# A change to a kernel

A Trainium2 kernel in raw Bass. Each change is traced through the code before it is run; then its result is given, and at the end why.

## The inputs

From the reference program:

~~~python
D_MODEL = 1024
BATCH = 1
SEQ = 256
DEPTH = 2
MEM_LEN = 256
EPS = 1e-6
N_A = DEPTH // 2
N_B = DEPTH - N_A
SSM_EXPAND = 2
D_INNER = SSM_EXPAND * D_MODEL
SSM_HEADDIM = 64
SSM_HEADS = D_INNER // SSM_HEADDIM
SSM_GROUPS = 4
SSM_HPG = SSM_HEADS // SSM_GROUPS
D_STATE = 128
D_CONV = 4
SSD_CHUNK = 256
CONV_DIM = D_INNER + 2 * SSM_GROUPS * D_STATE
IN_PROJ_DIM = D_INNER + CONV_DIM + SSM_HEADS
ATT_HEADS = 16
ATT_HEADDIM = D_MODEL // ATT_HEADS
MOBA_BLOCK = 256
MOBA_TOPK = 3
Q_CHUNK = 64
REL_BUCKETS = 32
REL_MAX_DIST = 128
MEM_HEADS = 4
MEM_HEADDIM = D_MODEL // MEM_HEADS
D_FF = -(-8 * D_MODEL // (3 * 256)) * 256
SEQ_ALIGN = 256
kernel_name = 'yoco_ssd_moba_hybrid'
_drawn_inputs = setup_inputs
def setup_inputs(seed: int = 0) -> dict:
    key = jax.random.key(seed)
    ks = jax.random.split(key, 32)
    f32 = jnp.float32
    D = D_MODEL
    def nrm(k, shape, fan_in):
        return jax.random.normal(k, shape, f32) * (fan_in ** -0.5)
    def gain(k, shape):
        return 1.0 + 0.05 * jax.random.normal(k, shape, f32)
    dt0 = jnp.exp(jax.random.uniform(ks[7], (N_A, SSM_HEADS), f32)
                  * (math.log(0.1) - math.log(0.001)) + math.log(0.001))
    dt0 = jnp.maximum(dt0, 1e-4)
    return {
        'x': jax.random.normal(ks[0], (BATCH, SEQ, D), f32),
        'mem': jax.random.normal(ks[1], (BATCH, MEM_LEN, D), f32),
        'mix_pre_g': gain(ks[2], (DEPTH, D)),
        'mix_post_g': gain(ks[3], (DEPTH, D)),
        'ssm_w_in': nrm(ks[4], (N_A, D, IN_PROJ_DIM), D),
        'ssm_conv_w': nrm(ks[5], (N_A, D_CONV, CONV_DIM), D_CONV),
        'ssm_conv_b': 0.01 * jax.random.normal(ks[6], (N_A, CONV_DIM), f32),
        'ssm_dt_bias': dt0 + jnp.log(-jnp.expm1(-dt0)),
        'ssm_a_log': jnp.log(jax.random.uniform(ks[8], (N_A, SSM_HEADS), f32, 1.0, 16.0)),
        'ssm_d': gain(ks[9], (N_A, SSM_HEADS)),
        'ssm_norm_g': gain(ks[10], (N_A, D_INNER)),
        'ssm_w_out': nrm(ks[11], (N_A, D_INNER, D), D_INNER),
        'kv_norm_g': gain(ks[12], (D,)),
        'w_kv': nrm(ks[13], (D, 2 * D), D),
        'moba_w_q': nrm(ks[14], (N_B, D, D), D),
        'moba_w_o': nrm(ks[15], (N_B, D, D), D),
        'rel_bias': 0.5 * jax.random.normal(ks[16], (REL_BUCKETS, ATT_HEADS), f32),
        'mem_norm_g': gain(ks[17], (D,)),
        'mem_pre_g': gain(ks[18], (DEPTH, D)),
        'mem_post_g': gain(ks[19], (DEPTH, D)),
        'mem_w_q': nrm(ks[20], (DEPTH, D, D), D),
        'mem_w_kv': nrm(ks[21], (DEPTH, D, 2 * D), D),
        'mem_w_o': nrm(ks[22], (DEPTH, D, D), D),
        'ffn_pre_g': gain(ks[23], (DEPTH, D)),
        'ffn_post_g': gain(ks[24], (DEPTH, D)),
        'ffn_w_gu': nrm(ks[25], (DEPTH, D, 2 * D_FF), D),
        'ffn_w_down': nrm(ks[26], (DEPTH, D_FF, D), D_FF),
    }
def setup_inputs(seed=0):
    import zlib
    import numpy as np
    out = dict(_drawn_inputs(seed))
    spreads = {}
    factors = {'ssm_conv_b': 4.614}
    for name, (base, spread) in spreads.items():
        noise = np.random.default_rng([zlib.crc32(name.encode()), seed]).standard_normal(out[name].shape)
        drawn = base * np.exp(spread * noise) if base else spread * noise
        out[name] = jnp.asarray(drawn.astype(out[name].dtype))
    for name, factor in factors.items():
        out[name] = (out[name] * factor).astype(out[name].dtype)
    return out
~~~

## The kernel

This version passes the check below. Parts that the changes do not touch are left out, as marked.

~~~python
import math
from contextlib import ExitStack
import concourse.bass as bass
from concourse import mybir
F32, F32R, BF16 = mybir.dt.float32, mybir.dt.float32r, mybir.dt.bfloat16
ALU = mybir.AluOpType
ACT = mybir.ActivationFunctionType
AX = mybir.AxisListType
P = 128
D = 1024
S = 256
ST = S // P
KD = D // P
EPS = 1e-6
DI = 2 * D
SSM_HEADS, SSM_GROUPS, NSTATE, HD = 32, 4, 128, 64
XT = DI // P
CONV = DI + 2 * SSM_GROUPS * NSTATE
CT = CONV // P
GT = XT // SSM_GROUPS
TAPS = 4
DFF = 2816
FT = DFF // P
AH = 16
MH = 4
BUCKETS, MAX_DIST = 32, 128
SLOTS = 4
UNIT = 2048
# ... lines 29 to 37 stand in the diff
PIECES = [
    ("xbc", 0, CONV // TC), ("z", 0, DI // TC), ("k0", 0, D // TC), ("v0", 0, 2), ("w_out", 0, XT // MR), ("v0", 2, 2),
    ("q0", 0, D // TC), ("wo0", 0, KD // MR), ("k1", 0, 2), ("gu0", 0, 2 * DFF // TC), ("down0", 0, FT // MR), ("k1", 2, 2),
    ("mq", 0, D // TC), ("v1", 0, 1), *[(name, i, 1) for name, i in MOBA_UNITS], ("v1", 1, 1), ("mo", 0, KD // MR), ("v1", 2, 2),
    ("q1", 0, D // TC), ("wo1", 0, KD // MR), ("gu1", 0, 2 * DFF // TC), ("down1", 0, FT // MR),
]
HEAD = 4
LAG = 2
WARM = [3, 4]
BLAG = 1
CB_STEP = 2
# ... lines 49 to 80 left out
def program(nc, A, out):
# ... lines 82 to 85 left out
    def unit_source(name, i):
# ... lines 87 to 92 left out
        if name in ("v0", "v1"):
            return row_tiles(A["mem_w_kv"][int(name[1])], 0, KD, D + i * TC, TC)
# ... lines 95 to 102 left out
        if name == "mv":
            return row_tiles(A["w_kv"], 0, KD, D + i * TC, TC)
        w = {"w_out": A["ssm_w_out"][0], "wo0": A["mem_w_o"][0], "wo1": A["mem_w_o"][1], "mo": A["moba_w_o"][0],
             "down0": A["ffn_w_down"][0], "down1": A["ffn_w_down"][1]}[name]
        return row_tiles(w, i * MR, MR, 0, D)
    with ExitStack() as ctx:
        at = [16512]
        def place(name, shape, dtype, offset=None):
            size = math.prod(shape[1:]) * (2 if dtype == BF16 else 4)
            where = at[0] if offset is None else offset
            if offset is None:
                at[0] += -(-size // 32) * 32
            return nc.alloc_sbuf_tensor_at(name, shape, dtype, offset=where)
        def sem(name):
            return ctx.enter_context(nc.semaphore(name))
        hi = place("w_hi", [P, SLOTS, UNIT], F32R)
        raw_at = at[0]
        raw = place("w_raw", [P, SLOTS, UNIT], F32)
        lo = place("w_lo", [P, SLOTS, UNIT], F32R, raw_at)
        x = place("x", [P, ST, D], F32)
        actT = place("actT", [P, KD, 2, S], F32R)
        actT_hi, actT_lo = actT[:, :, 0, :], actT[:, :, 1, :]
        memT_hi = place("memT_hi", [P, KD, S], F32R)
        memT_lo = place("memT_lo", [P, KD, S], F32R)
        at_memK = at[0]
        memK = place("memK", [P, KD, S], F32)
        memV = place("memV", [P, ST, D], F32)
        post_row = place("post_row", [P, D], F32)
        pre_row = place("pre_row", [P, D], F32)
        ntmp = place("ntmp", [P, ST, D], F32)
        const = place("const", [P, C_HOT], F32)
        hot = place("hot", [BUCKETS, S], F32, at_memK + 2048)
        brows = place("brows", [AH, 3 * P], F32, at_memK)
        stats = place("stats", [P, 6, 32], F32)
        gT = place("gT", [P, XT], F32)
        dT = place("dT", [P, XT], F32)
        small = place("small", [P, 8], F32)
        eps_col, one_col = small[:, 0:1], small[:, 1:2]
        phase = -(-at[0] // 128) * 128
        PHASE = 49152
        at[0] = phase + PHASE
        scratch = at[0]
        z = place("z", [P, XT, S], F32, phase)
# ... lines 146 to 150 left out
        dtw = place("dtw", [P, KD, SSM_HEADS], F32, phase + 41472)
        dtw_hi = place("dtw_hi", [P, KD, SSM_HEADS], F32R, phase + 42496)
        dtw_lo = place("dtw_lo", [P, KD, SSM_HEADS], F32R, phase + 43520)
        par_rows = place("par_rows", [P, 2, P], F32, phase + 44544)
        d_pair = place("d_pair", [P, 2], F32, phase + 46080)
        dt_row = place("dt_row", [P, 2, SSM_HEADS], F32, phase + 46112)
        dtc = place("dtc", [P, 8, ST, SSM_HEADS], F32, phase + 46368)
        cbT = place("cbT", [P, 2, CAUS], F32, phase + 40960)
        ysq = place("ysq", [P, 2, S], F32, phase + 44032)
        relb = place("relb", [BUCKETS, AH], F32, phase + 48416)
        mbias = place("mbias", [P, AH, CAUS], F32, phase)
# ... lines 162 to 165 left out
        mV = place("mV", [P, ST, D], F32, phase + 40960)
        qT = place("qT", [P, KD, S], F32, phase)
        hT_hi = place("hT_hi", [P, FT, S], F32R, phase)
        hT_lo = place("hT_lo", [P, FT, S], F32R, phase + FT * S * 4)
        def shared(name, shape, dtype, offset):
            t = place(name, shape, dtype, scratch + offset)
            return t, offset + math.prod(shape[1:]) * (2 if dtype == BF16 else 4)
        conv_acc, o = shared("conv_acc", [P, 2, 2, S], F32, 0)
        xtok, o = shared("xtok", [P, 3, ST, P], F32, 0)
        at_mt = o
        mt, o = shared("mt", [P, 3, 2, CAUS], F32, o)
        first_row, _ = shared("first_row", [P, D], F32, 0)
        ones_row, _ = shared("ones_row", [P, P], F32, 4096)
# ... lines 179 to 187 stand in the diff
        end_ssd = o
        prob, o = shared("prob", [P, 2, ST, S], F32, 0)
        probT, o = shared("probT", [P, 2, ST, S], F32, o)
        mstat, o = shared("mstat", [P, 4, ST * MH], F32, o)
        sc, o2 = shared("sc", [P, 3, 2, CAUS], F32, 0)
        scT, o2 = shared("scT", [P, 2, 2, CAUS], F32, o2)
        bstat, o2 = shared("bstat", [P, 4, ST, AH], F32, o2)
        gate, o3 = shared("gate", [P, 2, 2, S], F32, 0)
        hval, o3 = shared("hval", [P, 2, 2, S], F32, o3)
        top = scratch + max(end_ssd, o, o2, o3)
# ... lines 198 to 218 left out
        x_ready = sem("x_ready")
        u_ready = sem("u_ready")
        turned = sem("turned")
        turn_hi, turn_lo = sem("turn_hi"), sem("turn_lo")
        par_cleared = sem("par_cleared")
        par_turned = sem("par_turned")
        dtw_hi_done, dtw_lo_done = sem("dtw_hi_done"), sem("dtw_lo_done")
        dt_mm, dt_copied, dt_turned = sem("dt_mm"), sem("dt_copied"), sem("dt_turned")
        dt_biased, dt_logged = sem("dt_biased"), sem("dt_logged")
        dt_ready, cum_mm, cum_hi, cum_ready = sem("dt_ready"), sem("cum_mm"), sem("cum_hi"), sem("cum_ready")
# ... lines 229 to 235 stand in the diff
        ysum_added = sem("ysum_added")
        yn_ready, y_hi_done, y_lo_done = sem("yn_ready"), sem("y_hi_done"), sem("y_lo_done")
        a_mm, a_neg, a_exp, a_norm = sem("a_mm"), sem("a_neg"), sem("a_exp"), sem("a_norm")
        a_turned, a_probT, a_out, a_hi, a_lo = sem("a_turned"), sem("a_probT"), sem("a_out"), sem("a_hi"), sem("a_lo")
        b_mm, b_read, b_neg, b_exp, b_norm = sem("b_mm"), sem("b_read"), sem("b_neg"), sem("b_exp"), sem("b_norm")
        b_turned, b_probT, b_out, b_hi, b_lo = sem("b_turned"), sem("b_probT"), sem("b_out"), sem("b_hi"), sem("b_lo")
        bias_loaded = sem("bias_loaded")
        h_hi, h_lo = sem("h_hi"), sem("h_lo")
        head_mm, head_gate, head_up = sem("head_mm"), sem("head_gate"), sem("head_up")
        head_turned, head_hi, head_lo = sem("head_turned"), sem("head_hi"), sem("head_lo")
# ... lines 246 to 270 left out
        def added(k):
            return (GT - 1) * (k // GT) + k % GT
        def every_row(row):
            return bass.AP(row.tensor, row.offset, [[0, P]] + [list(d) for d in row.ap])
        block = ctx.enter_context(nc.Block())
        @block.sync
        def _(sp):
# ... lines 278 to 284 left out
            for t in range(ST):
                sp.dma_start(x[:, t, :], A["x"][0, t * P:(t + 1) * P, :]).then_inc(x_loaded[t], 16)
                if t == 0:
                    sp.dma_start(first_row[0:1, :], TURN_GAIN[0].unsqueeze(0)).then_inc(row_loaded, 16)
            sp.dma_start(const[:, 0:P], A["consts"][:, 0:P]).then_inc(ident_loaded, 16)
# ... lines 290 to 296 left out
            sp.dma_start(const[:, P:C_HOT], A["consts"][:, P:C_HOT]).then_inc(const_loaded, 16)
            for u in range(2, SLOTS):
                load(u)
            sp.dma_start(dtw[:], row_tiles(w_in, 0, KD, DI + CONV, SSM_HEADS)).then_inc(dtw_loaded, 16)
            for u in range(SLOTS, NUNITS):
                load(u)
            for t in range(ST):
                for half in range(2):
                    sp.wait_ge(x_ready, 4 * (len(POST_GAIN) - 1) + 2 * t + half + 1)
                    cols = slice(half * 512, half * 512 + 512)
# ... lines 307 to 309 left out
        def _(pool):
# ... lines 311 to 315 left out
            pool.dma_start(hot[:], A["consts"][0:BUCKETS, C_HOT:C_END]).then_inc(rows_loaded, 16)
            pool.wait_ge(par_loaded, 64)
            d_rows = slice(D_ROW, D_ROW + XT)
            pool.tensor_copy(par_rows[d_rows, 1, :].rearrange("c (e n) -> c e n", e=2), d_pair[d_rows, :].unsqueeze(2).broadcast_to([XT, 2, HD])).then_inc(consts_made, 1)
# ... lines 320 to 326 left out
            for n in range(6):
# ... lines 328 to 331 left out
                if n == 0:
                    for k in range(XT):
                        total, y = ysum[:, k // GT % 2, :], z[:, k, :]
                        pool.wait_ge(y_ready, k + 1)
                        if k % GT == 0:
                            if k >= 2 * GT:
                                pool.wait_ge(ssq_mm, k // GT - 1)
                            pool.tensor_tensor(total, y, y, ALU.mult).then_inc(ysq_ready, 1)
                        else:
                            if k > 2:
                                pool.wait_ge(ysum_added, added(k - 1))
                            pool.tensor_tensor(ysq[:, k % 2, :], y, y, ALU.mult).then_inc(ysq_ready, 1)
# ... lines 344 to 348 left out
                if n == 2:
# ... lines 350 to 352 left out
                    for pair in range(AH // 2):
                        pool.wait_ge(w_used, last_unit("down0") + 1 + pair)
                        heads = slice(2 * pair, 2 * pair + 2)
                        for c0, c, base in ((0, S, 0), (S, P, P)):
                            src = bass.AP(bias_rows.tensor, base + pair * 6 * P, [[1, P], [3 * P, 2], [1, c]])
                            pool.dma_start(mbias[:, heads, c0:c0 + c], src).then_inc(bias_loaded, 16)
        @block.tensor
        def _(pe):
            ident = const[:, C_ID:C_ID + P]
            tri_ones = const[:, C_TRI:C_TRI + S]
            def product(dst, passes, first, last):
                for n, (a, b) in enumerate(passes):
                    ins = pe.matmul(dst, a, b, start=first and n == 0, stop=last and n == len(passes) - 1,
                                    skip_group_check=True)
                return ins
            def t_unit(u, b, act_hi, act_lo, halves=range(2), i=0, per=0):
                slot = u % SLOTS
                pe.wait_ge(w_hi_done, i * per + (u + 1) if per else u + 1)
                for c in halves:
                    for k in range(KD):
                        cols = slice(k * TC + c * P, k * TC + (c + 1) * P)
                        pe.matmul(bank[:, b, c * S:(c + 1) * S], hi[:, slot, cols], act_hi[:, k, :],
                                  start=c == halves[0] and k == 0, stop=False, skip_group_check=True)
                for c in halves:
                    for k in range(KD):
                        cols = slice(k * TC + c * P, k * TC + (c + 1) * P)
                        pe.matmul(bank[:, b, c * S:(c + 1) * S], hi[:, slot, cols], act_lo[:, k, :],
                                  start=False, stop=False, skip_group_check=True)
                pe.wait_ge(w_lo_done, i * per + (u + 1) if per else u + 1)
                for c in halves:
                    for k in range(KD):
                        cols = slice(k * TC + c * P, k * TC + (c + 1) * P)
                        ins = pe.matmul(bank[:, b, c * S:(c + 1) * S], lo[:, slot, cols], act_hi[:, k, :],
                                        start=False, stop=k == KD - 1, skip_group_check=True)
                return ins
            def first_unit():
                for k in range(KD):
                    for c in range(2):
# ... lines 391 to 396 left out
                        cols = slice(k * TC + c * P, k * TC + (c + 1) * P)
                        pe.matmul(bank[:, 0, c * S:(c + 1) * S], hi[:, 0, cols], actT_hi[:, k, :],
                                  start=c == 0 and k == 0, stop=False, skip_group_check=True)
# ... lines 400 to 403 left out
                for k in range(KD):
                    for c in range(2):
                        if c == 0 and k % (KD // 2) == 0:
                            pe.wait_ge(turn_lo, 3 + k // (KD // 2))
                        cols = slice(k * TC + c * P, k * TC + (c + 1) * P)
                        pe.matmul(bank[:, 0, c * S:(c + 1) * S], hi[:, 0, cols], actT_lo[:, k, :],
                                  start=False, stop=False, skip_group_check=True)
                for k in range(KD):
                    for c in range(2):
# ... lines 413 to 416 left out
                        cols = slice(k * TC + c * P, k * TC + (c + 1) * P)
                        ins = pe.matmul(bank[:, 0, c * S:(c + 1) * S], lo[:, 0, cols], actT_hi[:, k, :],
                                        start=False, stop=k == KD - 1, skip_group_check=True)
                return ins
            def pair_unit(u, b, i=0, per=0):
                slot = u % SLOTS
                pe.wait_ge(w_hi_done, i * per + (u + 1) if per else u + 1)
                for c in range(2):
                    for k in range(KD):
                        cols = slice(k * TC + c * P, k * TC + (c + 1) * P)
                        pe.matmul(bank[:, b + c, :], hi[:, slot, cols], actT[:, k].rearrange("p e n -> p (e n)"), start=k == 0, stop=False,
                                  skip_group_check=True)
                pe.wait_ge(w_lo_done, i * per + (u + 1) if per else u + 1)
                for c in range(2):
                    for k in range(KD):
                        cols = slice(k * TC + c * P, k * TC + (c + 1) * P)
                        ins = pe.matmul(bank[:, b + c, S:2 * S], lo[:, slot, cols], actT_hi[:, k, :], start=False, stop=k == KD - 1,
                                        skip_group_check=True)
                return ins
            def v_products(slot, b, act, w, halves, first=False, last=False):
                for t in halves:
                    for k in range(KD):
                        cols = slice(k * TC, (k + 1) * TC)
                        ins = pe.matmul(bank[:, b, t * TC:(t + 1) * TC], act[:, k, t * P:(t + 1) * P], w[:, slot, cols],
                                        start=first and t == halves[0] and k == 0, stop=last and k == KD - 1, skip_group_check=True)
# ... lines 442 to 481 left out
            def m_part(name, act_hi, act_lo, ready, last_y=None):
                n = last_unit(name) - U[(name, 0)] + 1
                def part(i, t, half, r):
                    u, k = U[(name, i)], i * MR + r
                    ah, al = act_hi[:, k, t * P:(t + 1) * P], act_lo[:, k, t * P:(t + 1) * P]
                    cols = slice(r * D + half * 512, r * D + half * 512 + 512)
# ... lines 488 to 511 left out
            def turn(k, name=None, i=0, tokens=range(ST)):
                for t in tokens:
# ... lines 514 to 517 left out
                    for half in range(2):
# ... lines 519 to 522 left out
                        ins.then_inc(turned, 1)
                if name:
                    fill_half(name, i + 1, 1)
            def wo1_products(i, tokens, halves, rows=range(MR)):
                u = U[("wo1", i)]
                for t in tokens:
                    for r in rows:
                        k = i * MR + r
                        ah, al = actT_hi[:, k, t * P:(t + 1) * P], actT_lo[:, k, t * P:(t + 1) * P]
                        for half in halves:
                            cols = slice(r * D + half * 512, r * D + half * 512 + 512)
# ... lines 534 to 551 left out
            def warm(n):
                with pe.Fori(0, n):
                    for _ in range(4):
                        pe.matmul(bank[:, 2, 0:S], cum3[:, 0:P], cum3[:, 0:S], start=True, stop=True, skip_group_check=True)
# ... lines 556 to 563 left out
            def steps():
                pe.wait_ge(dtw_lo_done, 1)
                for k in range(KD):
                    ins = product(bank[0:SSM_HEADS, 6, 0:S],
# ... lines 568 to 570 left out
            def steps_turned():
                pe.wait_ge(dt_copied, 1)
                for t in range(ST):
                    ins = pe.transpose(bank[:, 7, t * SSM_HEADS:(t + 1) * SSM_HEADS], dt_heads[0:SSM_HEADS, t * P:(t + 1) * P],
                                       ident[0:SSM_HEADS, 0:SSM_HEADS])
# ... lines 576 to 588 left out
            def cumulate():
# ... lines 590 to 597 left out
                product(bank[0:3 * SSM_HEADS, 3, 0:S], [(three[0], tri_ones)], True, False)
                product(bank[0:3 * SSM_HEADS, 3, P:S], [(three[1], tri_ones[:, 0:P])], False, True).then_inc(cum_mm, 1)
            for i in range(DI // TC):
                banked("z", i, actT_hi, actT_lo, FREED[V_OF[("xbc", 9)]] if i < 2 else None)
                if i == 0:
                    steps()
# ... lines 604 to 610 left out
                if i == 6:
                    pe.wait_ge(rows_loaded, 64)
                    pe.wait_ge(cum_ready, 1)
# ... lines 614 to 616 left out
            def ssd_y(j):
                g = j // GT
                pe.wait_ge(mt_ready, j + 1)
                if j >= 2:
                    pe.wait_ge(y_ready, j - 1)
                for e in range(2):
                    rows = slice(e * HD, (e + 1) * HD)
                    pe.matmul(bank[rows, 3 + j % 2 * 3, 0:S], xtok[:, j % 3, 0, rows], mt[:, j % 3, e, 0:S],
                              start=True, stop=False, skip_group_check=True)
                    ins = pe.matmul(bank[rows, 3 + j % 2 * 3, P:S], xtok[:, j % 3, 1, rows], mt[:, j % 3, e, S:CAUS],
                                    start=False, stop=True, skip_group_check=True)
                ins.then_inc(y_mm, 1)
            def ssd_ssq(g):
                pe.wait_ge(cb_ready, min(g + 3, SSM_GROUPS))
                if g:
                    pe.wait_ge(rs_ready, g)
                pe.wait_ge(ysum_added, (GT - 1) * (g + 1))
                product(bank[:, 2, 0:S], [(tri_ones[:, P:S], ysum[:, g % 2, :])], True, True).then_inc(ssq_mm, 1)
            def ssd_cb(g):
                Bt, Ct = xbc[:, XT + g, :], xbc[:, XT + SSM_GROUPS + g, :]
                product(bank[:, 2, 0:S], [(Bt[:, 0:P], Ct)], True, True)
                product(bank[:, 2, S:CAUS], [(Bt[:, P:S], Ct[:, P:S])], True, True).then_inc(cb_mm, 1)
            pe.wait_ge(brow_ready, 1)
            ssd_cb(0)
            for j in range(XT + LAG):
                if j < XT:
                    g = j // GT
                    if j:
                        pe.wait_ge(xtok_ready, j)
                    for t in range(ST):
                        ins = pe.transpose(bank[:, 7, t * P:(t + 1) * P], xbc[:, j, t * P:(t + 1) * P], ident)
                    ins.then_inc(xtok_mm, 1)
                    for e in range(2):
                        h = 2 * j + e
                        if h >= 2:
# ... lines 652 to 660 stand in the diff
                            pe.wait_ge(rs_ready, g - 1)
                        ssd_cb(g + 1)
                if j < XT:
                    if j in SSD_FILLS:
                        fill_half(*SSD_FILLS[j])
                if LAG <= j < XT + LAG:
                    ssd_y(j - LAG)
                if j >= XT and j in SSD_FILLS:
                    fill_half(*SSD_FILLS[j])
                if j > LAG + 1 and (j - LAG - 2) % GT == GT - 1:
                    ssd_ssq((j - LAG - 2) // GT)
            def w_out_ready(i):
                if i == 0:
                    pe.wait_ge(xtok_ready, XT)
                if i == 2:
                    ssd_ssq(SSM_GROUPS - 1)
                pe.wait_ge(y_lo_done, i * MR // GT + 1)
            m_part("w_out", y_hi, y_lo, w_out_ready, last_y=lambda: pe.wait_ge(y_ready, XT))
            turn(2, "v0", 2)
            def memory_attention(layer):
                h0 = layer * MH
                query = f"q{layer}"
                def scores(h):
# ... lines 684 to 689 left out
                    for t in range(ST):
                        for kk in range(2):
                            ins = pe.matmul(bank[:, b, t * S:(t + 1) * S], qT[:, 2 * h + kk, t * P:(t + 1) * P],
                                            memK[:, 2 * h + kk, :], start=kk == 0, stop=kk == 1, skip_group_check=True)
                    ins.then_inc(a_mm, 1)
                banked(query, 0, actT_hi, actT_lo)
                for s in range(MH + 2):
# ... lines 697 to 711 left out
                    if s >= 2:
# ... lines 713 to 716 left out
                        for d in range(2):
                            for m in range(ST):
                                c = (2 * h + d) * P
                                ins = pe.matmul(bank[:, 2 + h % 2, d * S:(d + 1) * S], memV[:, m, c:c + P],
                                                probT[:, h % 2, m, :], start=m == 0, stop=m == 1, skip_group_check=True)
# ... lines 722 to 790 left out
            for s in range(pairs + BLAG + 1):
# ... lines 792 to 795 left out
                if s < pairs:
# ... lines 797 to 801 left out
                    for a in range(2):
                        rows = slice(a * HD, (a + 1) * HD)
                        pe.matmul(bank[:, 4 + a, 0:S], mqT[rows, s, P:S], mkT[rows, s, :], start=True, stop=True, skip_group_check=True)
                        ins = pe.matmul(bank[:, 4 + a, S:CAUS], mqT[rows, s, 0:P], mkT[rows, s, 0:P], start=True, stop=True, skip_group_check=True)
# ... lines 806 to 817 left out
                if s > BLAG:
# ... lines 819 to 824 left out
                    for a in range(2):
                        rows = slice(a * HD, (a + 1) * HD)
                        cols = slice((2 * p + a) * HD, (2 * p + a + 1) * HD)
                        pe.matmul(bank[rows, 2 + p % 2, 0:S], mV[:, 0, cols], scT[:, p % 2, a, 0:S], start=True, stop=False, skip_group_check=True)
                        ins = pe.matmul(bank[rows, 2 + p % 2, P:S], mV[:, 1, cols], scT[:, p % 2, a, S:CAUS], start=False, stop=True, skip_group_check=True)
# ... lines 830 to 837 left out
        def _(act):
# ... lines 839 to 844 left out
            def hi_part(u, part):
                assert u == done[0]
                cols = slice(part * UNIT // 2, (part + 1) * UNIT // 2)
# ... lines 848 to 857 left out
            def statistic_halves(c, t, src, *ready):
                first, first_mean = small[:, 2 + t:3 + t], small[:, 4 + t:5 + t]
                for half, (s, count) in enumerate(ready):
                    cols = slice(half * 512, half * 512 + 512)
# ... lines 862 to 865 left out
                    if half == 0:
                        own.mark(act.activation(first_mean, first, ACT.Identity, bias=eps_col, scale=1.0 / D))
                own.wait()
                own.mark(act.activation(stats[:, 1, c:c + 1], stats[:, 0, c:c + 1], ACT.Ln, bias=first_mean, scale=1.0 / D))
                own.wait()
                act.activation(stats[:, 2, c:c + 1], stats[:, 1, c:c + 1], ACT.Exp, scale=-0.5).then_inc(stat_ready, 1)
            def statistic(c, t, src):
                act.activation(ntmp[:, t, :], src, ACT.Square, accum_out=stats[:, 0, c:c + 1]).then_inc(sum_ready, 1)
                act.wait_ge(sum_ready, c + 1)
                own.mark(act.activation(stats[:, 1, c:c + 1], stats[:, 0, c:c + 1], ACT.Ln, bias=eps_col, scale=1.0 / D))
                own.wait()
                act.activation(stats[:, 2, c:c + 1], stats[:, 1, c:c + 1], ACT.Exp, scale=-0.5).then_inc(stat_ready, 1)
            def turn(k, dst, tokens=range(ST)):
                for t in tokens:
                    for half in range(2):
                        act.wait_ge(turned, 4 * k + 2 * t + half + 1)
# ... lines 882 to 956 left out
            for i in range(DI // TC):
                hi_upto(U[("z", i)] + 2)
                if i == 1:
                    act.wait_ge(dt_mm, 1)
                    act.activation(dt_heads[0:SSM_HEADS, :], bank[0:SSM_HEADS, 6, 0:S], ACT.Copy).then_inc(dt_copied, 1)
# ... lines 962 to 980 left out
                if i == 5:
                    act.wait_ge(cum_mm, 1)
                    act.activation(cum3[0:3 * SSM_HEADS, 0:S], bank[0:3 * SSM_HEADS, 3, 0:S], ACT.Copy).then_inc(cum_hi, 1)
            def copy_cb(g):
                act.wait_ge(cb_mm, g + 1)
                act.activation(cbT[:, g % 2, :], bank[:, 2, 0:CAUS], ACT.Copy).then_inc(cb_ready, 1)
            act.preload_act_table_set("natural_log_exp_and_others")
            copy_cb(0)
            for j in range(XT + LAG + 3):
                c = j - LAG
                if j < XT:
                    g = j // GT
# ... lines 993 to 996 left out
                    for h in (2 * j, 2 * j + 1):
                        act.wait_ge(row_mm, h + 1)
                        row, decay = bank[:, 4 + h % 2, :], mt[:, j % 3, h % 2, :]
                        act.activation(decay[:, 0:S], row[:, 0:S], ACT.Exp, bias=dtc[:, 7, 0, h:h + 1])
                        act.activation(decay[:, S:CAUS], row[:, S:CAUS], ACT.Exp, bias=dtc[:, 7, 1, h:h + 1]).then_inc(decay_ready, 1)
                    if j % GT == CB_STEP and g + 1 < SSM_GROUPS:
# ... lines 1003 to 1005 left out
                if c > 1 and c % GT == 1:
                    act.wait_ge(ssq_mm, c // GT)
                    own.mark(act.activation(rs[:, 0, :], bank[:, 2, 0:S], ACT.Ln, bias=eps_col, scale=1.0 / (GT * P)))
                    own.wait()
                    act.activation(rs[:, 1, :], rs[:, 0, :], ACT.Exp, scale=-0.5).then_inc(rs_ready, 1)
                if c > 2 and c % GT == 2:
                    g = c // GT - 1
                    act.wait_ge(yn_ready, g + 1)
                    act.activation(y_hi[:, g * GT:(g + 1) * GT, :], z[:, g * GT:(g + 1) * GT, :], ACT.Copy).then_inc(y_hi_done, 1)
# ... lines 1015 to 1027 left out
            def memory_attention(layer):
                copies(f"q{layer}", 0)
                for s in range(MH + 3):
                    if s + 1 < MH:
                        copies(f"q{layer}", s + 1)
                    if s < MH:
                        n, b = layer * MH + s, 4 + s % 2
                        act.wait_ge(a_neg, n + 1)
                        for t in range(ST):
                            col = 2 * s + t
                            ins = act.activation(prob[:, s % 2, t, :], bank[:, b, t * S:(t + 1) * S], ACT.Exp,
                                                 bias=mstat[:, 1, col:col + 1], scale=(D // MH) ** -0.5,
                                                 accum_out=mstat[:, 2, col:col + 1])
# ... lines 1041 to 1050 left out
            def feed_forward(layer):
# ... lines 1052 to 1083 left out
                if layer:
                    for j in (HEAD, HEAD + 1):
                        unit(j, 0, 0, slice(HEAD, HEAD + 2))
# ... lines 1087 to 1090 left out
                else:
# ... lines 1092 to 1094 left out
                    for j in (20, 21):
                        unit(j, 0, 0, slice(FT - 2, FT))
# ... lines 1097 to 1116 left out
            for s in range(pairs + BLAG + 2):
# ... lines 1118 to 1122 left out
                if s < pairs:
                    act.wait_ge(b_neg, s + 1)
                    for t, c0, c1 in ((1, 0, S), (0, S, CAUS)):
# ... lines 1126 to 1135 left out
                if BLAG <= s < pairs + BLAG:
                    p = s - BLAG
                    act.wait_ge(b_turned, p + 1)
                    act.activation(scT[:, p % 2], bank[:, 6:8, 0:CAUS], ACT.Copy).then_inc(b_probT, 1)
# ... lines 1140 to 1152 left out
        def _(dve):
# ... lines 1154 to 1159 left out
            def lo_part(u, part):
                assert u == done[0]
                cols = slice(part * UNIT // 2, (part + 1) * UNIT // 2)
# ... lines 1163 to 1179 left out
            def inverse_rms(c, gains=None):
# ... lines 1181 to 1184 left out
                if c < 4:
                    own.mark(dve.tensor_scalar(v, total, -0.5 / D, -0.5 * EPS, ALU.mult, ALU.add))
                else:
                    own.mark(dve.tensor_scalar(v0, total0, -0.5 / D, -0.5 * EPS, ALU.mult, ALU.add))
# ... lines 1189 to 1192 left out
                    own.mark(dve.tensor_scalar(v, total, -0.5 / D, v0, ALU.mult, ALU.add))
# ... lines 1194 to 1197 left out
                own.mark(dve.scalar_tensor_tensor(out=step, in0=r, scalar=v, in1=r, op0=ALU.mult, op1=ALU.mult))
                own.wait()
                own.mark(dve.tensor_scalar(result, step, 1.5, r, ALU.add, ALU.mult))
                own.wait()
            def normalise(k, c, t, src, fresh=True):
# ... lines 1203 to 1206 left out
                for half in range(2):
                    cols = slice(half * 512, half * 512 + 512)
                    dve.scalar_tensor_tensor(out=ntmp[:, t, cols], in0=src[:, t, cols], scalar=stats[:, 5, c:c + 1],
                                             in1=pre_row[:, cols] if k else bank[:, half, :], op0=ALU.mult, op1=ALU.mult).then_inc(u_ready, 1)
            def turn(k, dst_hi, dst_lo, tokens=range(ST)):
                for t in tokens:
                    for half in range(2):
                        dve.wait_ge(turn_hi, 4 * k + 2 * t + half + 1)
                        part = (slice(None), slice(half * 4, half * 4 + 4), slice(t * P, (t + 1) * P))
# ... lines 1216 to 1219 left out
            def update(n):
                for t in range(ST):
# ... lines 1222 to 1224 left out
                    def gains(half):
                        cols = slice(half * 512, half * 512 + 512)
                        own.mark(dve.tensor_tensor(ntmp[:, t, cols], bank[:, 4 + 2 * t + half, :], post_row[:, cols], ALU.mult))
# ... lines 1228 to 1233 left out
                    for half in range(2):
                        cols = slice(half * 512, half * 512 + 512)
                        dve.scalar_tensor_tensor(out=x[:, t, cols], in0=ntmp[:, t, cols], scalar=stats[:, 5, c:c + 1],
                                                 in1=x[:, t, cols], op0=ALU.mult, op1=ALU.add).then_inc(x_ready, 1)
# ... lines 1238 to 1252 left out
            own.mark(dve.memset(cum3[:], 0.0))
# ... lines 1254 to 1258 left out
            dve.wait_ge(w_loaded[0], 16)
            dve.tensor_copy(hi[:, 0, 0:UNIT // 2], raw[:, 0, 0:UNIT // 2]).then_inc(first_hi, 1)
            turn(0, actT_hi, actT_lo)
            lo_part(0, 0)
            lo_part(0, 1)
            dve.wait_ge(par_turned, 1)
            dve.tensor_copy(cw[:, 0:TAPS * CT], bank[:, 3, 0:TAPS * CT])
            dve.tensor_copy(cw[:, TAPS * CT:TAPS * CT + CT], bank[:, 3, P:P + CT])
            dve.tensor_copy(gT[:], bank[:, 3, P + G_ROW:P + G_ROW + XT])
# ... lines 1268 to 1276 stand in the diff
            dve.tensor_tensor(sel_bf[:], sel_bf[:], thirds[2], ALU.add)
            def steps_biased():
                dve.wait_ge(dt_turned, 1)
                dve.wait_ge(rows_loaded, 64)
                own.mark(dve.memset(brows[:, S:3 * P], NEG))
                bias_row = dt_row[:, 0:1, :].broadcast_to([P, ST, SSM_HEADS])
                dt_raw = bank[:, 7, 0:ST * SSM_HEADS].rearrange("p (t h) -> p t h", t=ST)
                dve.tensor_tensor(dtc[:, 1], dt_raw, bias_row, ALU.add).then_inc(dt_biased, 1)
            def steps_ready():
# ... lines 1286 to 1293 left out
                own.mark(dve.tensor_tensor(dtc[:, 6], dtc[:, 6], dtc[:, 2], ALU.mult))
# ... lines 1295 to 1301 left out
                for t in range(ST):
                    ins = dve.scalar_tensor_tensor(out=adt3[:, t], in0=dtc[:, 5, t:t + 1, :].broadcast_to([P, 3, SSM_HEADS]), scalar=-1.0,
                                                   in1=dt_row[:, 1:2, :].broadcast_to([P, 3, SSM_HEADS]), op0=ALU.mult, op1=ALU.mult)
                ins.then_inc(dt_ready, 1)
            with dve.Fori(0, 3) as i:
                n0 = own.n
                per = 8
                for j in range(4):
                    lo_unit(2 + j, i, 4)
                    dve.wait_ge(conv_first, i * 4 + (j + 1))
                    for tap in (2, 1, 0):
# ... lines 1313 to 1315 left out
                        for c in range(2):
                            acc = conv_acc[:, j % 2, c, back:S]
                            ins = dve.scalar_tensor_tensor(out=acc, in0=tiles(j)[:, c, 0:S - back],
                                                           scalar=cw[:, bass.ds(i * 8 + (tap * CT + 2 * j + c), 1)],
                                                           in1=acc, op0=ALU.mult, op1=ALU.add)
# ... lines 1321 to 1329 left out
            for i in range(DI // TC):
# ... lines 1331 to 1338 left out
                if i == 5:
                    dve.wait_ge(cum_mm, 1)
                    dve.wait_ge(dt_ln, 1)
                    own.mark(dve.scalar_tensor_tensor(out=dtc[:, 7], in0=bank[:, 2, 0:ST * SSM_HEADS].rearrange("p (t h) -> p t h", t=ST),
                                                      scalar=-1.0, in1=dtc[:, 3], op0=ALU.mult, op1=ALU.add))
                    dve.wait_ge(cum_hi, 1)
                    pieces, third = slice(0, 3 * SSM_HEADS), slice(2 * SSM_HEADS, 3 * SSM_HEADS)
                    middle = slice(SSM_HEADS, 2 * SSM_HEADS)
                    own.mark(dve.tensor_tensor(cum_rest[pieces, :], bank[pieces, 3, 0:S], cum3[pieces, 0:S], ALU.subtract))
                    own.wait()
                    own.mark(dve.tensor_copy(cum_mid[pieces, :], cum_rest[pieces, :]))
                    own.wait()
                    dve.tensor_copy(cum3[middle, 0:S], cum_mid[middle, :])
                    own.mark(dve.tensor_tensor(cum3[third, 0:S], cum_rest[third, :], cum_mid[third, :], ALU.subtract))
                    own.wait()
                    dve.tensor_copy(cum3[:, S:CAUS], cum3[:, P:S]).then_inc(cum_ready, 1)
# ... lines 1355 to 1369 stand in the diff
                                                      in1=bank[:, 3 + c % 2 * 3, 0:S], op0=ALU.mult, op1=ALU.add))
                    own.wait()
                    dve.tensor_tensor(z[:, c, :], z[:, c, :], xbc[:, c, :], ALU.mult).then_inc(y_ready, 1)
                if c == XT + 1:
                    lo_upto(U[("w_out", 3)])
                if c > 1 and c % GT == 1:
                    g = c // GT - 1
                    dve.wait_ge(rs_ready, g + 1)
                    dve.wait_ge(y_ready, GT * (g + 1))
                    for k in range(g * GT, (g + 1) * GT):
                        ins = dve.scalar_tensor_tensor(out=z[:, k, :], in0=z[:, k, :], scalar=gT[:, k:k + 1],
                                                       in1=rs[:, 1, :], op0=ALU.mult, op1=ALU.mult)
                    ins.then_inc(yn_ready, 1)
                if c > 2 and c % GT == 2:
                    g = c // GT - 1
                    group = slice(g * GT, (g + 1) * GT)
# ... lines 1386 to 1392 left out
            def memory_attention(layer):
                scale = (D // MH) ** -0.5
                fills(f"q{layer}", 0)
                for s in range(MH + 3):
# ... lines 1397 to 1399 left out
                    cols = slice(2 * s, 2 * s + 2)
                    if s < MH:
# ... lines 1402 to 1404 left out
                        dve.tensor_scalar(mstat[:, 1, cols], mstat[:, 0, cols], -scale, None, ALU.mult).then_inc(a_neg, 1)
                    if s < MH:
# ... lines 1407 to 1409 left out
                        for t in range(ST):
                            ins = dve.tensor_scalar(prob[:, s % 2, t, :], prob[:, s % 2, t, :], mstat[:, 3, 2 * s + t:2 * s + t + 1], None, ALU.mult)
# ... lines 1412 to 1419 left out
            def feed_forward(layer):
# ... lines 1421 to 1424 left out
                def head_value(t, p):
                    dve.wait_ge(*((w_used, u0 + 2 * p + 2) if t else (head_mm, 2 * p + 2)))
                    dve.wait_ge(head_gate, 2 * t + p + 1)
                    dve.tensor_tensor(hval[:, p, t, :], bank[:, 3 - 2 * p, t * TC:(t + 1) * TC], gate[:, p, t, :], ALU.mult).then_inc(head_up, 1)
                def head_rest(t):
                    dve.wait_ge(head_hi, t + 1)
                    part = (slice(None), slice(0, HEAD), slice(t * P, (t + 1) * P))
# ... lines 1432 to 1444 left out
                def unit(j, i, per, tile):
# ... lines 1446 to 1454 left out
                    if j % 2:
                        dve.wait_ge(t_out["dve"], i * 4 + (d0 + j + 1) if per else d0 + j + 1)
                        dve.wait_ge(gate_ready, i * 2 + (h0 + j // 2 + 1) if per else h0 + j // 2 + 1)
                        dve.tensor_tensor(hval[:, b], hval[:, b], gate[:, b], ALU.mult).then_inc(h_ready, 1)
                        dve.wait_ge(h_hi, i * 2 + (h0 + j // 2 + 1) if per else h0 + j // 2 + 1)
                        dve.tensor_tensor(hT_lo[:, tile, :], hval[:, b], hT_hi[:, tile, :].bitcast(F32), ALU.subtract).then_inc(h_lo, 1)
                if layer:
                    for j in (HEAD, HEAD + 1):
                        unit(j, 0, 0, slice(HEAD, HEAD + 2))
# ... lines 1464 to 1467 left out
                else:
# ... lines 1469 to 1471 left out
                    for j in (20, 21):
                        unit(j, 0, 0, slice(FT - 2, FT))
# ... lines 1474 to 1492 left out
            for s in range(pairs + BLAG + 2):
                if s == 0:
                    dve.wait_ge(bias_loaded, 16 * AH)
                if s < pairs:
# ... lines 1497 to 1499 left out
                    dve.scalar_tensor_tensor(out=sc[:, s % 3], in0=bank[:, 4:6, 0:CAUS], scalar=HD ** -0.5,
                                             in1=mbias[:, 2 * s:2 * s + 2, :], op0=ALU.mult, op1=ALU.add).then_inc(b_read, 1)
                    dve.wait_ge(b_read, s + 1)
                    heads = slice(2 * s, 2 * s + 2)
                    dve.tensor_reduce(bstat[:, 0, 1, heads], sc[:, s % 3, :, 0:S], AX.X, ALU.max)
                    own.mark(dve.tensor_reduce(bstat[:, 0, 0, heads], sc[:, s % 3, :, S:CAUS], AX.X, ALU.max))
                    own.wait()
                    dve.tensor_scalar(bstat[:, 1, :, heads], bstat[:, 0, :, heads], -1.0, None, ALU.mult).then_inc(b_neg, 1)
                if s + 1 < len(MOBA_UNITS):
                    fills(*MOBA_UNITS[s + 1])
                if s < pairs:
                    p = s
                    heads = slice(2 * p, 2 * p + 2)
                    dve.wait_ge(b_exp, p + 1)
                    own.mark(dve.reciprocal(bstat[:, 3, :, heads], bstat[:, 2, :, heads]))
                    own.wait()
                    for t, c0, c1 in ((1, 0, S), (0, S, CAUS)):
                        for a in range(2):
                            h = 2 * p + a
                            ins = dve.tensor_scalar(sc[:, p % 3, a, c0:c1], sc[:, p % 3, a, c0:c1], bstat[:, 3, t, h:h + 1], None, ALU.mult)
# ... lines 1520 to 1529 left out
            update(3)
            turn(6, actT_hi, actT_lo, [1])
            memory_attention(1)
            m_part("wo1")
            update(4)
            feed_forward(1)
            update(5)
def shape_constants():
    import numpy as np
    consts = np.zeros((P, C_END), np.float32)
# ... lines 1540 to 1546 stand in the diff
        large = exact + int(math.log(max(n, exact) / exact) / math.log(MAX_DIST / exact) * (BUCKETS - exact) + 1e-9)
        consts[n if n < exact else min(large, BUCKETS - 1), C_HOT + i] = 1.0
    return consts
_INS = ["x", "mem", "mix_pre_g", "mix_post_g", "ssm_w_in", "ssm_conv_w", "ssm_conv_b", "ssm_dt_bias", "ssm_a_log",
        "ssm_d", "ssm_norm_g", "ssm_w_out", "kv_norm_g", "w_kv", "moba_w_q", "moba_w_o", "rel_bias", "mem_norm_g",
        "mem_pre_g", "mem_post_g", "mem_w_q", "mem_w_kv", "mem_w_o", "ffn_pre_g", "ffn_post_g", "ffn_w_gu", "ffn_w_down"]
def kernel(**inputs):
    import numpy as _np
    import concourse.bacc as _bacc
    from concourse import mybir as _mybir
# ... lines 1557 to 1561 left out
    for name in _INS + ["consts"]:
        a = arrays[f"in_{name}_dram"]
        A[name] = nc.dram_tensor(f"in_{name}_dram", a.shape, _mybir.dt.from_np(a.dtype), kind="ExternalInput").ap()
    out = nc.dram_tensor("out_0_dram", (1, S, D), F32, kind="ExternalOutput").ap()
# ... lines 1566 to 1568 left out
~~~

## The check

Each version is built for the chip and then run in the instruction-level simulator with its race detector on. The run must end, and the outputs must be finite and agree with the reference within bounds. A version can fail by a data race, a semaphore race, a deadlock, NaN or inf, wrong values, a read of memory that it has not written, or a refusal by the build. The simulator fills memory that was never written with NaN and refuses most reads of bytes that still belong to an earlier tile.

## Change 1, to the kernel above

~~~diff
--- before.py
+++ after.py
@@ -29,9 +29,10 @@
 TC = UNIT // KD
 MR = UNIT // D
 NEG = -1e30
+BIG = 3e38
 G_ROW, D_ROW = 32, 64
 CAUS = P + S
-C_ID, C_TRI, C_CAUS, C_HOT, C_END = 0, P, P + S, 2 * P + S, 2 * P + 2 * S
+C_ID, C_TRI, C_HOT, C_END = 0, P, P + S, P + 2 * S
 MOBA_UNITS = [(name, i) for i in range(D // TC) for name in ("mk", "mv")]
 KIND = {"xbc": "T", "z": "T", "w_out": "M", "k0": "T", "v0": "V", "q0": "T", "wo0": "M", "gu0": "T", "down0": "M",
         "mq": "T", "mk": "T", "mv": "V", "mo": "M", "k1": "T", "v1": "V", "q1": "T", "wo1": "M", "gu1": "T", "down1": "M"}
@@ -179,9 +180,7 @@
         cum_rest, o1 = shared("cum_rest", [P, S], F32, at_mt + 2048)
         cum_mid, o1 = shared("cum_mid", [P, S], BF16, o1)
         adt3, o1 = shared("adt3", [P, ST, 3, SSM_HEADS], F32, o1)
-        mask_bf, o = shared("mask_bf", [P, 2, P], BF16, max(o, o1, 4096))
-        id_bf, o = shared("id_bf", [P, P], BF16, o)
-        sel_bf, o = shared("sel_bf", [P, SSM_HEADS], BF16, o)
+        sel_bf, o = shared("sel_bf", [P, SSM_HEADS], BF16, max(o, o1, 4096))
         cum3, o = shared("cum3", [P, CAUS], BF16, o)
         ysum, o = shared("ysum", [P, 2, S], F32, o)
         rs, o = shared("rs", [P, 2, S], F32, o)
@@ -229,7 +228,7 @@
         dt_ln = sem("dt_ln")
         brow_mm, brow_ready, brow_stored = sem("brow_mm"), sem("brow_ready"), sem("brow_stored")
         conv_first, conv_silu = sem("conv_first"), sem("conv_silu")
-        cb_mm, cb_ready = sem("cb_mm"), sem("cb_ready")
+        cb_mm, cb_ready, cb_causal = sem("cb_mm"), sem("cb_ready"), sem("cb_causal")
         xtok_mm, xtok_ready = sem("xtok_mm"), sem("xtok_ready")
         row_mm, decay_ready, mt_ready = sem("row_mm"), sem("decay_ready"), sem("mt_ready")
         y_mm, y_ready, ysq_ready, ssq_mm, rs_ready = sem("y_mm"), sem("y_ready"), sem("ysq_ready"), sem("ssq_mm"), sem("rs_ready")
@@ -652,9 +651,7 @@
                             pe.wait_ge(decay_ready, h - 1)
                         one = sel_bf[:, h:h + 1].broadcast_to([P, P])
                         row = bank[:, 4 + h % 2, 0:CAUS]
-                        pe.matmul(row, one, cum3[:], start=True, stop=False, skip_group_check=True)
-                        diagonal = row.rearrange("p (b n) -> p b n", n=P)[:, 0:3:2, :]
-                        pe.matmul(diagonal, id_bf[:], mask_bf[:], start=False, stop=True, skip_group_check=True).then_inc(row_mm, 1)
+                        pe.matmul(row, one, cum3[:], start=True, stop=True, skip_group_check=True).then_inc(row_mm, 1)
                     if j % GT == CB_STEP and g + 1 < SSM_GROUPS:
                         pe.wait_ge(cb_ready, g + 1)
                         if g > 1:
@@ -1268,9 +1265,6 @@
             dve.tensor_copy(dT[:], bank[:, 3, P + D_ROW:P + D_ROW + XT]).then_inc(t_out["dve"], 1)
             lo_upto(1)
             dve.wait_ge(const_loaded, 16)
-            dve.tensor_copy(id_bf[:], const[:, C_ID:C_ID + P])
-            for n in range(2):
-                dve.tensor_copy(mask_bf[:, n, :], const[:, C_CAUS:C_CAUS + P])
             thirds = [const[:, C_ID + n * SSM_HEADS:C_ID + (n + 1) * SSM_HEADS] for n in range(3)]
             own.mark(dve.tensor_tensor(sel_bf[:], thirds[0], thirds[1], ALU.add))
             own.wait()
@@ -1355,15 +1349,24 @@
             dve.wait_ge(brow_mm, 1)
             dve.tensor_copy(brows[:, 0:S], bank[0:AH, 2, 0:S]).then_inc(brow_ready, 1)
             dve.wait_ge(t_out["act"], FREED[V_OF[("z", 7)]][1])
+            triangle = const[:, C_TRI:C_TRI + P].unsqueeze(1).broadcast_to([P, 2, P])
+            def causal(g):
+                dve.wait_ge(cb_ready, g + 1)
+                diagonal = cbT[:, g % 2, :].rearrange("p (b n) -> p b n", n=P)[:, 0:3:2, :]
+                dve.tensor_tensor(diagonal, diagonal, triangle, ALU.mult).then_inc(cb_causal, 1)
+            causal(0)
             for j in range(XT + LAG + 3):
                 c = j - LAG
                 if j < XT:
                     g = j // GT
                     if j % GT == 0:
-                        dve.wait_ge(cb_ready, g + 1)
+                        dve.wait_ge(cb_causal, g + 1)
                     dve.wait_ge(decay_ready, 2 * j + 2)
-                    dve.tensor_tensor(mt[:, j % 3], mt[:, j % 3], cbT[:, g % 2:g % 2 + 1, :].broadcast_to([P, 2, CAUS]),
-                                      ALU.mult).then_inc(mt_ready, 1)
+                    dve.scalar_tensor_tensor(out=mt[:, j % 3], in0=mt[:, j % 3], scalar=BIG,
+                                             in1=cbT[:, g % 2:g % 2 + 1, :].broadcast_to([P, 2, CAUS]),
+                                             op0=ALU.min, op1=ALU.mult).then_inc(mt_ready, 1)
+                    if j % GT == CB_STEP + 1 and g + 1 < SSM_GROUPS:
+                        causal(g + 1)
                 if 0 <= c < XT:
                     dve.wait_ge(y_mm, c + 1)
                     own.mark(dve.scalar_tensor_tensor(out=xbc[:, c, :], in0=xbc[:, c, :], scalar=dT[:, c:c + 1],
@@ -1540,7 +1543,6 @@
     consts[:, C_ID:C_ID + P] = np.eye(P)
     consts[:, C_TRI:C_TRI + P] = np.triu(np.ones((P, P)))
     consts[:, C_TRI + P:C_TRI + S] = 1.0
-    consts[:, C_CAUS:C_CAUS + P] = np.tril(np.full((P, P), NEG), -1)
     exact = BUCKETS // 2
     for i in range(S):
         n = S - 1 - i
~~~

### Trace

1. The hunks in order.
 - Constants: `BIG = 3e38` is added. `C_CAUS` goes, so C_ID=0, C_TRI=128, C_HOT=384, C_END=640.
 - Scratch: `mask_bf` (512 B) and `id_bf` (256 B) go. `sel_bf`, `cum3`, `ysum`, `rs` move down.
 - Semaphore `cb_causal` is added.
 - PE: the row matmul into banks 4/5 becomes one `start=True, stop=True` product, and the mask matmul goes.
 - DVE prologue: the copies into `id_bf` and `mask_bf` go.
 - DVE SSD loop: `causal(g)` multiplies the diagonal blocks of `cbT[:, g % 2]` by a triangle. The mt product becomes min(BIG) then multiply.
 - `shape_constants`: the C_CAUS fill goes.

2. Constant columns. `const` is now [P, 384]. The first DMA fills `const[:, 0:P]`, the second `const[:, P:C_HOT]`, which is 128..383 and holds the triangle at 128..255 and the ones at 256..383. `hot` takes `C_HOT:C_END`, 256 columns, equal to its S width. `consts[n..., C_HOT + i]` with i up to 255 ends at 639. The array is `np.zeros((P, C_END))`, so it is filled exactly. `NEG` still serves the `brows` memset. The indices agree.

3. Scratch offsets. `conv_acc` is 2·2·256·4 = 4096 B at 0. `xtok` is 3072 B at 0. `mt` is 3·2·384·4 = 9216 B at 3072, ending at 12288. `cum_rest` starts at 5120 and ends at 6144, `cum_mid` ends at 6656, and `adt3` with 192 elements ends by 7424. So `max(o, o1, 4096)` is 12288. `sel_bf` is 12288..12352, `cum3` ends at 13120, `ysum` at 15168, `rs` at 17216. `first_row` and `ones_row` stop at 4608. None of the SSD buffers overlap.

4. Later tenants of those bytes. `sc` ends at 9216, `scT` at 15360, `bstat` at 15872. `scT` and `bstat` now reach into `rs[:, 0]` (15168..16192) where `ysum` used to lie. Could that be an unordered reuse? `rs[:, 0]` is written and read by ACT alone, and its Exp increments `rs_ready`. DVE waits `rs_ready, g + 1` before the last normalisation, far ahead of the attention that writes `bstat`, and ACT, the `scT` writer, waits `yn_ready, g + 1`, which DVE raises after that normalisation. The ssq matmuls, which read `ysum`, precede `rs` through `ssq_mm`. Ordered.

5. The mask orientation. `ssd_cb` computes Bt^T·Ct, so partition p is the source token and the column the target token. Columns 0:256 are source block 0 against both target blocks; 256:384 are source block 1 against target block 1. `rearrange("p (b n) -> p b n", n=P)[:, 0:3:2, :]` picks blocks 0 and 2, which are exactly the two diagonal blocks. `np.triu` gives 1 where column ≥ partition, so target ≥ source is kept. The old mask put NEG at column < partition. Both drop the same entries.

6. PE rows. `cum3` holds 96 used partitions, and the rest are zero from `dve.memset(cum3[:], 0.0)`. The product writes 384 fp32 columns, 1536 B, in one bank. With `start=True` it overwrites, so no stale value is added. `row_mm` still rises once per head: ACT waits h+1, from 1 to 64. Consistent.

7. Removed copies: did any wait go with them? `dve.wait_ge(const_loaded, 16)` stays. The sum `sel_bf` still reads the identity thirds. No wait is lost.

8. First trip of the DVE loop. `causal(0)` waits `cb_ready` 1, given by `copy_cb(0)` ahead of the ACT loop, and increments `cb_causal` to 1. At j=0, g=0 DVE waits `cb_causal` 1. The Trainium skill says the VectorE drain does not make a same-engine read after write safe without a semaphore; here that wait is the semaphore. The triangle bytes were awaited by `const_loaded` earlier on DVE.

9. Middle trip. At j=3, `3 % 4 == CB_STEP + 1`, so `causal(1)` waits `cb_ready` 2. ACT issues `copy_cb(1)` in its j=2 trip, before the j=3 decays that DVE has already awaited through `decay_ready` 8. PE issues `ssd_cb(1)` at j=2, waiting only `cb_ready` 1 there. So nothing in that chain needs DVE to pass j=3, and no cycle arises. At j=4 DVE waits `cb_causal` 2. Last: j=11 runs `causal(3)`, j=12 waits 4; j=15 has g+1=4 and skips it.

10. Deeper cycle check for g=2: PE at j=10 waits `rs_ready` 1. ACT gives it at c=5, j=7. DVE's new wait for `cb_ready` 4 sits at j=11, after everything j=7 needs. No cycle.

11. Reuse of a `cbT` slot. `copy_cb(2)` at ACT j=6 rewrites slot 0. Its DVE users are `causal(0)` and mt for j=0..3. The lines 1003 to 1005 are left out, as are 993 to 996, so the wait there that orders ACT behind these users is not printed. However `causal(0)` is completed before mt of j=0 by step 8, so any order that protects the old readers of slot 0 covers the new access as well. `causal(2)` follows `cb_ready` 3. PE and ssq never read `cbT`. No new race.

12. Unmasked exponent. The decay is Exp(cum[target] − cum[source] + ln dt). On masked entries the difference is positive. With a up to 16 and dt near 0.1, 128 steps can sum past 88, so Exp may give inf in `mt`. Does inf·0 form NaN? `op0=ALU.min` with 3e38, below the fp32 maximum, comes first; then 3e38 × 0 = 0. The off-diagonal block has a non-positive difference apart from ln dt, so BIG never changes a kept entry. A kept value is as before.

13. Could the inf itself fail? It lives in `mt` between ACT and DVE, and its only reader is the min. The check states that outputs must be finite; whether an intermediate inf is rejected is not shown. This remains a risk, not a finding.

14. Legality. `scalar_tensor_tensor` with a float immediate and a broadcast in1 appears with the same form for `adt3`. All operands are fp32 in SBUF at start partition 0, so the two-input quadrant hazard does not arise. The in-place writes are element for element at the same addresses.

15. Weighing. Order, space, indices and mask agree. The riskiest new access is the read of `mt` holding inf, closed by `op0=ALU.min, op1=ALU.mult` against zeroed diagonal entries; next is the in-place `cbT` write, closed by the `cb_causal` wait. The forecast is a pass, with a residual chance that an intermediate inf is refused.

Verdict before the run: it passes the check (chance of passing: 73 in 100).

### Result

The version produced NaN or inf.

~~~text
NonfiniteError: dt.float32@bank_set+2560:[[4096, 128], [1, 256]]_acted has 1974 nonfinite elements, 6.024169921875%
~~~

## Trying a fix

Step 12 computed this inf and step 13 left its refusal open. `bank_set+2560`, 256 columns, is bank 5's `row[:, 0:S]`; its Exp result holds the 1974 nonfinite elements. `ALU.min` acts too late: a repair must bound the exponent before Exp, without clipping `ln dt` on kept entries.

~~~diff
--- before.py
+++ after.py
@@ -995,6 +995,9 @@
                         act.wait_ge(row_mm, h + 1)
                         row, decay = bank[:, 4 + h % 2, :], mt[:, j % 3, h % 2, :]
-                        act.activation(decay[:, 0:S], row[:, 0:S], ACT.Exp, bias=dtc[:, 7, 0, h:h + 1])
-                        act.activation(decay[:, S:CAUS], row[:, S:CAUS], ACT.Exp, bias=dtc[:, 7, 1, h:h + 1]).then_inc(decay_ready, 1)
+                        act.activation(decay[:, 0:S], row[:, 0:S], ACT.Relu, bias=dtc[:, 7, 0, h:h + 1], scale=-1.0)
+                        own.mark(act.activation(decay[:, S:CAUS], row[:, S:CAUS], ACT.Relu, bias=dtc[:, 7, 1, h:h + 1], scale=-1.0))
+                        own.wait()
+                        act.activation(decay[:, 0:S], decay[:, 0:S], ACT.Exp, bias=dtc[:, 3, 0, h:h + 1], scale=-1.0)
+                        act.activation(decay[:, S:CAUS], decay[:, S:CAUS], ACT.Exp, bias=dtc[:, 3, 1, h:h + 1], scale=-1.0).then_inc(decay_ready, 1)
                     if j % GT == CB_STEP and g + 1 < SSM_GROUPS:
                         copy_cb(g + 1)
@@ -1334,6 +1337,5 @@
                     dve.wait_ge(cum_mm, 1)
                     dve.wait_ge(dt_ln, 1)
-                    own.mark(dve.scalar_tensor_tensor(out=dtc[:, 7], in0=bank[:, 2, 0:ST * SSM_HEADS].rearrange("p (t h) -> p t h", t=ST),
-                                                      scalar=-1.0, in1=dtc[:, 3], op0=ALU.mult, op1=ALU.add))
+                    own.mark(dve.tensor_copy(dtc[:, 7], bank[:, 2, 0:ST * SSM_HEADS].rearrange("p (t h) -> p t h", t=ST)))
                     dve.wait_ge(cum_hi, 1)
                     pieces, third = slice(0, 3 * SSM_HEADS), slice(2 * SSM_HEADS, 3 * SSM_HEADS)
~~~

Relu forms max(cum[source] - cum[target], 0), so Exp's argument never exceeds `dtc[:, 3]`, likely ln dt; masked entries stay finite and kept ones keep their value. `own.wait()` orders the Exp behind the Relu writes, and `decay_ready` still counts one per head. Left-out lines carry the risk: another use of `dtc[:, 7]`, or `dtc[:, 3]` being rewritten. Both seem unlikely, so a pass is expected. Chance of passing: 84 in 100.

The patched version passed the check.

The run confirms that with the exponent bounded before Exp no activation result is refused and the values agree; it was not run on a chip. The patch cures the fault and keeps the triangle on `cbT`. It gives up the one-pass decay: ScalarE now makes four activations per head with a wait between. `ALU.min` with `BIG` is left idle. That `dtc[:, 3]` holds ln dt and `dtc[:, 7]` has no other use rested on left-out lines.

## Why change 1 failed

The rule that decides the case comes from the check and the message: an inf in the result of an activation is a failure, whatever a later instruction makes of it. Before the change, the matmul of `id_bf` and `mask_bf` added NEG to the non-causal entries in PSUM, ahead of Exp.

On a chip, min gives 3e38 and 3e38 × 0 is 0, so likely only the checker objects; a chip was not run.

The trace in hindsight. Steps 12 and 13 weighed the inf wrongly. Step 12 derived "Exp may give inf" correctly, then asked only whether inf·0 forms NaN and closed it with the min on VectorE. Step 13 then called the inf "a risk, not a finding", because rejection of an intermediate inf "is not shown". The check lists "NaN or inf" among the failures without limiting it to outputs, so an inf on the way had to weigh as a likely failure.

Step 15 repeated the fault by naming the read of `mt` as the riskiest access, when the write was already the failure. `BIG` itself announced that overflow was expected.

The offsets in steps 3 and 4, recounted, hold, as do the indices of step 2 and the blocks of step 5. Step 3's "None of the SSD buffers overlap" is too wide: by its own figures `cum_rest`, `cum_mid` and `adt3` (5120 to 7424) lie inside `mt`, and `conv_acc` shares bytes with `xtok` and `mt`; the change left that sharing as it was. Step 6 miscounts: `SSM_HEADS` is 32, so the `row_mm` waits run from 1 to 32, not to 64; the count still matches, one increment per head. Neither slip bears on the failure.

To carry over. When a change moves a mask from before an exponential to after it, compute the largest unmasked exponent. If it passes about 88 in fp32, the activation itself yields inf under this check, whatever a later min or multiply does.
